# A change to a kernel

A Trainium2 kernel in Tile. Each change is traced through the code before it is run; then its result is given, and at the end why.

## The inputs

From the reference program:

~~~python
D_MODEL = 1024
BATCH = 1
SEQ = 1024
DEPTH = 2
GRID_W = 64
N_MIXERS = 2
NA_HEADS = 16
NA_HEAD_DIM = D_MODEL // NA_HEADS
NA_KH = 8
NA_KW = 16
DA_HEADS = 8
DA_HEAD_DIM = D_MODEL // (2 * DA_HEADS)
Q_BLOCK = 128
T5_BUCKETS = 32
T5_MAX_DIST = 128
D_FF = 2816
CONV_WIDTH = 3
PLE_DIM = 256
N_NORMS = 5
N_A_LAYERS = (DEPTH + 1) // 2
N_B_LAYERS = DEPTH // 2
EPS = 1e-6
kernel_name = "hybrid_natten_diffattn_convglu_encoder"
_drawn_inputs = setup_inputs
def setup_inputs(seed: int = 0) -> dict:
    key = jax.random.key(seed)
    ks = jax.random.split(key, 20)
    f32 = jnp.float32
    D, F = D_MODEL, D_FF
    nrm = lambda k, s: jax.random.normal(k, s, f32)
    return {
        'x': nrm(ks[0], (BATCH, SEQ, D)),
        'p': nrm(ks[1], (DEPTH, BATCH, SEQ, PLE_DIM)),
        'norm_g': 1.0 + 0.05 * nrm(ks[2], (DEPTH, N_NORMS, D)),
        'na_w_qkv': nrm(ks[3], (N_A_LAYERS, D, 3 * D)) * D ** -0.5,
        'na_rpb': 0.1 * nrm(ks[4], (N_A_LAYERS, NA_HEADS, 2 * NA_KH - 1, 2 * NA_KW - 1)),
        'na_w_o': nrm(ks[5], (N_A_LAYERS, D, D)) * D ** -0.5,
        'da_w_qkv': nrm(ks[6], (N_B_LAYERS, D, 3 * D)) * D ** -0.5,
        'da_lambda': 0.1 * nrm(ks[7], (N_B_LAYERS, 4, DA_HEAD_DIM)),
        'da_subln_g': 1.0 + 0.05 * nrm(ks[8], (N_B_LAYERS, 2 * DA_HEAD_DIM)),
        'da_w_o': nrm(ks[9], (N_B_LAYERS, D, D)) * D ** -0.5,
        't5_table': 0.1 * nrm(ks[10], (T5_BUCKETS, DA_HEADS)),
        'ffn_w_in': nrm(ks[11], (DEPTH, D, 2 * F)) * D ** -0.5,
        'ffn_conv_w': nrm(ks[12], (DEPTH, CONV_WIDTH, F)) * CONV_WIDTH ** -0.5,
        'ffn_conv_b': 0.02 * nrm(ks[13], (DEPTH, F)),
        'ffn_w_out': nrm(ks[14], (DEPTH, F, D)) * F ** -0.5,
        'ple_w_gate': nrm(ks[15], (DEPTH, D, D)) * D ** -0.5,
        'ple_w_proj': nrm(ks[16], (DEPTH, PLE_DIM, D)) * PLE_DIM ** -0.5,
    }
def setup_inputs(seed=0):
    import zlib
    import numpy as np
    out = dict(_drawn_inputs(seed))
    spreads = {}
    factors = {'t5_table': 3.679, 'ffn_conv_b': 3.834}
    for name, (base, spread) in spreads.items():
        noise = np.random.default_rng([zlib.crc32(name.encode()), seed]).standard_normal(out[name].shape)
        drawn = base * np.exp(spread * noise) if base else spread * noise
        out[name] = __import__('jax').numpy.asarray(drawn.astype(out[name].dtype))
    for name, factor in factors.items():
        out[name] = (out[name] * factor).astype(out[name].dtype)
    return out
~~~

## The kernel

This version passes the check below. Parts that the changes do not touch are left out, as marked.

~~~python
import math
from contextlib import ExitStack
import concourse.bass as bass
import concourse.tile as tile
from concourse import mybir
from concourse._compat import with_exitstack
F32 = mybir.dt.float32
F32R = mybir.dt.float32r
AF = mybir.ActivationFunctionType
ALU = mybir.AluOpType
PSUM = bass.MemoryType.PSUM
DRAM = bass.MemoryType.DRAM
P = 128
D = 1024
SEQ = 1024
NT = SEQ // P
KT = D // P
ROWS = 16
NB = 8
CI = 8
KEYS = 3 * P
N_HEADS = 16
D_HEADS = 8
FT = 22
PK = 2
EPS = 1e-6
LAMBDA_INIT = 0.8 - 0.6 * math.exp(-0.3)
RPITCH = 31
CW = 31 * RPITCH
RW = 1440
FW = 2 * SEQ - 1
TW = FW - P + 1
BIG = 1e30
class Trunk:
    def __init__(self, ctx, tc, ins, out, taps=None):
        self.ctx, self.tc, self.nc = ctx, tc, tc.nc
        self.i, self.out, self.taps = ins, out, taps or {}
        pool = lambda name, bufs, **k: ctx.enter_context(tc.tile_pool(name=name, bufs=bufs, reuse_waits="tile", **k))
        self.const = pool("const", 1)
        self.small = pool("small", 4)
        self.raw = pool("raw", 3)
        self.ws = pool("ws", 4)
        self.r1 = pool("r1", 4)
        self.r2 = pool("r2", 4)
        self.pj = pool("pj", 2, space=PSUM)
        self.tr = pool("tr", 2, space=PSUM)
        self.dram = pool("dram", 1, space=DRAM)
        self.n = 0
    def uid(self, s):
        self.n += 1
        return f"{s}_{self.n}"
    def page(self, pool, tag, shape=(P, D), dt=F32, **k):
        return pool.tile(list(shape), dt, tag=tag, name=self.uid(tag), **k)
    def col(self, tag):
        return self.small.tile([P, 1], F32, tag=tag, name=self.uid(tag))
    def bank(self, pool=None):
        return (pool or self.tr).tile([P, 512], F32, tag="b1", name=self.uid("b1"))
    def scratch(self, name, shape):
        if name in self.taps:
            return self.taps[name]
        return self.dram.tile(list(shape), F32, tag=name, name=name)
    def split(self, src, hi, lo, scale=None):
        nc = self.nc
        if scale is None:
            nc.scalar.activation(hi, src, AF.Copy)
            nc.vector.tensor_tensor(out=lo, in0=src, in1=hi.bitcast(F32), op=ALU.subtract)
        else:
            nc.scalar.activation(hi, src, AF.Copy, scale=scale)
            nc.vector.scalar_tensor_tensor(
                out=lo, in0=src, scalar=scale, in1=hi.bitcast(F32), op0=ALU.mult, op1=ALU.subtract
            )
    def load_split(self, src, shape=(P, D), dst=None, scale=None):
        raw = self.page(self.raw, "raw", shape)
        self.nc.sync.dma_start(raw, src)
        if dst is None:
            hi, lo = self.page(self.ws, "ws", shape, F32R), self.page(self.ws, "ws", shape, F32R)
        else:
# ... lines 78 to 88 stand in the diff
        nc.scalar.activation(junk, src, AF.Square, scale=scale, accum_out=ss)
        return self.rstd_of(ss, width)
    def rstd_of(self, ss, width):
        nc = self.nc
        nc.vector.tensor_scalar(out=ss, in0=ss, scalar1=1.0 / width, scalar2=EPS, op0=ALU.mult, op1=ALU.add)
        nc.gpsimd.tensor_tensor(out=ss, in0=ss, in1=self.mhalf, op=ALU.pow)
        return ss
    def normed(self, x, h, g=None, tag="ss"):
        r = self.rstd(x, h, D, tag=tag)
        if g is None:
            self.nc.vector.tensor_scalar_mul(h, x, r)
        else:
            self.nc.vector.scalar_tensor_tensor(out=h, in0=x, scalar=r, in1=g, op0=ALU.mult, op1=ALU.mult)
    def transposed(self, h, put, pool=None, groups=(0, 1)):
        for g in groups:
            t = self.bank(pool)
            for k in range(4):
# ... lines 106 to 113 stand in the diff
        if blocked:
            return ap.rearrange("(r c i) d -> c r i d", r=ROWS, c=NB)[t]
        return ap[t * P : t * P + P]
    def constants(self):
        nc, c = self.nc, self.const
        self.ident = c.tile([P, P], F32, tag="ident", name="ident")
        nc.sync.dma_start(self.ident, self.i["c_ident"])
        self.mhalf = c.tile([P, 1], F32, tag="mhalf", name="mhalf")
        nc.vector.memset(self.mhalf, -0.5)
    def late_constants(self):
        nc, c = self.nc, self.const
        self.convw = c.tile([P, 2, 4, FT], F32, tag="convw", name="convw")
        nc.sync.dma_start(self.convw, self.i["conv"])
        self.g4 = c.tile([P, 2, KT], F32, tag="g4", name="g4")
        nc.sync.dma_start(self.g4, self.i["g4"])
        self.subg = c.tile([P, 1], F32, tag="subg", name="subg")
        nc.sync.dma_start(self.subg, self.i["subln"])
        nc.vector.tensor_scalar_mul(self.subg, self.subg, 1.0 - LAMBDA_INIT)
    def lam(self):
        nc, c = self.nc, self.const
        lam = self.page(self.raw, "raw", (P, 4, 64))
        nc.sync.dma_start(lam, self.i["da_lambda"].rearrange("a b -> (a b)").partition_broadcast(P).rearrange("p (a b) -> p a b", a=4))
        e = []
        for k in range(2):
            s = c.tile([P, 1], F32, tag=f"lams{k}", name=f"lams{k}")
            pr = self.page(self.raw, "raw", (P, 64))
            nc.vector.tensor_tensor_reduce(
                out=pr, in0=lam[:, 2 * k], in1=lam[:, 2 * k + 1], scale=1.0, scalar=0.0,
                op0=ALU.mult, op1=ALU.add, accum_out=s,
            )
            nc.scalar.activation(s, s, AF.Exp)
            e.append(s)
        self.neglam = c.tile([P, 1], F32, tag="neglam", name="neglam")
        nc.vector.scalar_tensor_tensor(
            out=self.neglam, in0=e[1], scalar=-LAMBDA_INIT, in1=e[0], op0=ALU.add, op1=ALU.subtract
        )
    def hT_pages(self, pool, tag):
        hi = [self.page(pool, tag, (P, 4, SEQ), F32R) for _ in range(2)]
        lo = [self.page(pool, tag, (P, 4, SEQ), F32R) for _ in range(2)]
        return hi, lo
    def put_hT(self, hT, t, unblock=False):
        def put(g, ps):
            hi, lo = hT[0][g], hT[1][g]
            if unblock:
                v = lambda a: a.rearrange("p k (r c i) -> p k r c i", r=ROWS, c=NB)[:, :, :, t, :]
                self.split(ps.rearrange("p k (r i) -> p k r i", r=ROWS), v(hi), v(lo))
            else:
                self.split(ps, hi[:, :, t * P : t * P + P], lo[:, :, t * P : t * P + P])
        return put
    def hT_of(self, hT, kt, sl):
        return hT[0][kt // 4][:, kt % 4, sl], hT[1][kt // 4][:, kt % 4, sl]
    def proj(self, w, hT, dst, tb, a=0, b=512):
        for kt in range(KT):
# ... lines 167 to 171 left out
    def project(self, w, hT, dst, tb, a=0, b=512):
        for _ in self.proj(w, hT, dst, tb, a, b):
            pass
    def wblock(self, src):
        return self.load_split(src, (P, KT, P))
    def first_weights(self, layer):
        W = self.i["qkv"][layer]
        return self.wblock(W[KT]), self.wblock(W[0]), []
    def qkv_stream(self, layer, hT, x, first, mid):
        nc = self.nc
        W = self.i["qkv"][layer]
        wk, wq, begun = first
        own = [slice(0, 64), slice(64, 128)]
        values = lambda: None
        for j in range(KT):
            A = self.page(self.r2, "r2", (P, 4, SEQ), F32R)
            B = self.page(self.r2, "r2", (P, 4, SEQ), F32R)
            Q, KH, KL = [A[:, 0], A[:, 1]], [A[:, 2], A[:, 3]], [B[:, 0], B[:, 1]]
            def keys(tb):
                s = slice(tb * 512, tb * 512 + 512)
                ps, a = begun.pop(0) if begun else (self.bank(self.pj), 0)
# ... lines 193 to 206 left out
            def queries(tb):
                s = slice(tb * 512, tb * 512 + 512)
                ps, a = begun.pop(0) if begun else (self.bank(self.pj), 0)
# ... lines 210 to 234 left out
            if layer == 0:
                v = B[:, 2:4].rearrange("p a (t m w) -> p (a t) m w", t=4, m=2)
                def put(g, t):
                    o, t = v[:, 4 * g : 4 * g + 4], t.rearrange("p k (m w) -> p k m w", m=2)
                    self.split(t, o[:, :, :, 0:64], o[:, :, :, 64:128])
            else:
                v = self.page(x, "v", (P, KT, P))
                def put(g, t):
                    nc.scalar.activation(v[:, 4 * g : 4 * g + 4], t, AF.Copy)
            vT = self.page(self.raw, "raw")
            for tb in range(2):
                ps = self.bank(self.pj)
# ... lines 247 to 264 left out
    def begin(self, stream):
        self.stream, self.qk, self.v, self.credit = stream, {}, {}, 0.0
# ... lines 267 to 278 left out
    def na_bias(self, x, h):
# ... lines 280 to 282 left out
        dst = bass.AP(f.tensor, f.offset + 8 * RPITCH, [[CI * RW + RPITCH, ROWS], [RW + 1, CI], [1, 465]])
        nc.sync.dma_start(dst, self.i["na_rpb"][h].partition_broadcast(P))
        S = self.page(x, "shift", (P, 16, RPITCH), bufs=1)
# ... lines 286 to 300 left out
        nc.scalar.activation(e, e, AF.Exp, bias=mn, scale=-1.0, accum_out=sm)
        return sm
    def na_scores(self, x, n):
        nc = self.nc
        mm = nc.tensor.matmul
# ... lines 306 to 309 left out
        E = self.page(x, "E", (P, 2, KEYS))
        first = []
# ... lines 312 to 331 left out
    def na_turn(self, x, n, g):
        E, first, blocks = self.chunk[n][:3]
        if g == 0:
            self.chunk[n] += tuple(self.page(x, a, (P, 6 * P), F32R, bufs=3) for a in ("Ahi", "Alo"))
        hi, lo = self.chunk[n][3:]
# ... lines 337 to 343 left out
    def na_values(self, x, n, oT):
# ... lines 345 to 347 left out
        _, _, blocks, hi, lo = self.chunk.pop(n)
# ... lines 349 to 352 left out
        for i, (kb, u, w, at) in enumerate(steps):
# ... lines 354 to 369 left out
    def na(self, hT, oT, first, mid):
        nc = self.nc
        N = 4 * N_HEADS
        with self.tc.tile_pool(name="xa0", bufs=2, reuse_waits="tile") as x, \
# ... lines 374 to 405 left out
    def da_tables(self):
# ... lines 407 to 412 left out
        for c in range(4):
            s = slice(c * 512, min(c * 512 + 512, FW))
            ps = self.bank()[:D_HEADS, : s.stop - s.start]
# ... lines 416 to 419 left out
        W = FW + P
# ... lines 421 to 426 left out
    def da_scores(self, x, n, m):
        nc = self.nc
        mm = nc.tensor.matmul
# ... lines 430 to 436 left out
        for half in range(2):
# ... lines 438 to 467 left out
    def da_values(self, x, n):
        nc = self.nc
        V = self.v[2 * (n // NT)]
        _, r0, wT = self.chunk[n]
# ... lines 472 to 479 left out
    def da_out(self, x, n, oT):
# ... lines 481 to 483 left out
        tr = b[:, P : 2 * P]
# ... lines 485 to 494 left out
    def da(self, hT, oT, first, mid):
        N = NT * D_HEADS
        with self.tc.tile_pool(name="xa1", bufs=2, reuse_waits="tile") as x, \
# ... lines 498 to 524 left out
    def psum(self, name, bufs):
        return self.tc.tile_pool(name=self.uid("ps" + name), bufs=bufs, space=PSUM, reuse_waits="tile")
    def resident(self, pool, tag, src, scale=None, beside=None, at=KT):
        hi = [self.page(pool, tag, (P, 4, D), F32R) for _ in range(2)]
        lo = [self.page(pool, tag, (P, 4, D), F32R) for _ in range(2)]
        for kt in range(KT):
            if kt == at:
                beside()
            self.load_split(src[kt * P : kt * P + P], dst=(hi[kt // 4][:, kt % 4], lo[kt // 4][:, kt % 4]),
                            scale=None if scale is None else scale[:, kt : kt + 1])
        return [(hi[kt // 4][:, kt % 4], lo[kt // 4][:, kt % 4]) for kt in range(KT)]
    def times(self, out, sta, mov, first=True):
        for _ in self.times_steps(out, sta, mov, first):
            pass
    def times_steps(self, out, sta, mov, first=True, last=True):
        mm = self.nc.tensor.matmul
        n = len(sta)
        for k, ((sh, sl), (wh, wl)) in enumerate(zip(sta, mov)):
            for z, (a, b) in enumerate(((sh, wh), (sh, wl), (sl, wh))):
                for half in range(len(out)):
                    w = slice(half * 512, half * 512 + 512)
                    mm(out[half], a, b[:, w], start=first and k + z == 0, stop=last and k == n - 1 and z == 2)
                if z == 0:
                    yield
            yield
    def out_part(self, layer, t):
        raw = self.page(self.raw, "raw", (P, KT - 1, P))
        self.nc.sync.dma_start(raw, self.oT[layer][: KT - 1, :, t * P : t * P + P].rearrange("j p t -> p j t"))
        hi, lo = self.page(self.ws, "ws", (P, KT, P), F32R), self.page(self.ws, "ws", (P, KT, P), F32R)
        self.split(raw, hi[:, : KT - 1], lo[:, : KT - 1])
        return hi, lo
    def first_out(self, layer):
        src = self.i[("na_w_o", "da_w_o")[layer]]
        parts = []
        self.W = self.resident(self.r1, "r1", src, None, lambda: parts.extend(self.out_part(layer, 0)), (5, 7)[layer])
        hi, lo = parts
        m = [self.bank(self.pj), self.bank(self.pj)]
# ... lines 562 to 573 stand in the diff
                self.split(last[:, t * P : t * P + P], hi[:, KT - 1], lo[:, KT - 1])
# ... lines 575 to 587 stand in the diff
                else:
                    m = pm.tile([P, D], F32, tag="m", name=self.uid("m"))
                    m = [m[:, :512], m[:, 512:]]
                    self.times(m, part, W)
                ss = [self.col("ss"), self.col("sy")]
                for half in range(2):
                    nc.scalar.activation(h[:, half * 512 : half * 512 + 512], m[half], AF.Square, accum_out=ss[half])
                nc.vector.tensor_tensor(out=ss[0], in0=ss[0], in1=ss[1], op=ALU.add)
                r = self.rstd_of(ss[0], D)
# ... lines 597 to 693 stand in the diff
            f = f_acc[t]
            xi = self.page(self.raw, "raw")
            nc.sync.dma_start(xi, x1[rows[t]])
            h[t] = self.page(x, "h", bufs=2)
            r = self.rstd(f, h[t], D)
            nc.vector.scalar_tensor_tensor(out=f, in0=f, scalar=r, in1=g3, op0=ALU.mult, op1=ALU.mult)
            nc.vector.tensor_tensor(out=f, in0=f, in1=xi, op=ALU.add)
            self.normed(f, h[t])
        def turn(t):
            hi, lo = part[t] = [self.page(self.ws, "ws", (P, KT, P), F32R) for _ in range(2)]
            self.transposed(h[t], lambda g, ps: self.split(ps, hi[:, 4 * g : 4 * g + 4], lo[:, 4 * g : 4 * g + 4]))
        def gate(t, o):
            f = f_acc[t]
            e[t] = self.page(self.raw, "raw")
            nc.sync.dma_start(e[t], self.pp[layer][rows[t]])
            for w in (slice(0, 512), slice(512, D)) if last and t == NT - 1 else (slice(0, D),):
                nc.scalar.activation(o[:, w], o[:, w], AF.Sigmoid)
                nc.vector.tensor_tensor(out=e[t][:, w], in0=e[t][:, w], in1=o[:, w], op=ALU.mult)
                nc.vector.tensor_tensor(out=f[:, w], in0=f[:, w], in1=e[t][:, w], op=ALU.add)
                nc.sync.dma_start(x3[rows[t]][:, w], f[:, w])
            if not last:
                self.normed(f, e[t], g0, tag="sx")
        def to_next(t, groups=(0, 1)):
            self.transposed(e[t], self.put_hT(hT, t), self.pj if t < NT - 2 else None, groups)
# ... lines 718 to 727 stand in the diff
                o = pg.tile([P, D], F32, tag="g", name=self.uid("g"))
                hi, lo = part[t]
                sta = [(hi[:, k], lo[:, k]) for k in range(KT)]
                if last and t == NT - 1:
                    for half in (slice(0, 512), slice(512, D)):
                        self.times((o[:, half],), sta, [(a[:, half], b[:, half]) for a, b in W])
                else:
                    self.times((o[:, :512], o[:, 512:]), sta, W)
                gate(t, o)
                if t + 2 < NT:
# ... lines 738 to 744 stand in the diff
        b = self.page(self.r2, "r2", (P, 2, 2, D), F32R)
        for k in range(2):
            rows = slice(k * P, k * P + P)
            self.load_split(self.i["pT"][layer][rows], dst=(a[:, k, 0], a[:, k, 1]))
            self.load_split(self.i["ple_w_proj"][layer][rows], dst=(b[:, k, 0], b[:, k, 1]))
        yield
        for t in range(NT):
            s = slice(t * P, t * P + P)
            e = self.page(self.ws, "ws")
            for half in range(2):
                w = slice(half * 512, half * 512 + 512)
                o = self.bank(self.pj)
                for k in range(2):
                    self.mm3(o, (a[:, k, 0, s], a[:, k, 1, s]), (b[:, k, 0, w], b[:, k, 1, w]), k == 0, k == 1)
                    yield
                nc.scalar.activation(e[:, w], o, AF.Copy)
            nc.sync.dma_start(self.pp[layer][s], e)
    def enter(self, hT):
        nc = self.nc
        hs = [self.page(self.r2, "r2", (P, 4, D)) for _ in range(2)]
        with self.tc.tile_pool(name="xe", bufs=1, reuse_waits="tile") as x:
            turn = lambda u, groups=(0, 1): self.transposed(hs[u // 4][:, u % 4], self.put_hT(hT, u), groups=groups)
            begun = []
            def begin(w):
                ps = self.bank(self.pj)
                self.project(w, hT, ps, 0, 0, 256)
                begun.append((ps, 256))
            for t in range(NT):
                xi = self.page(x, "x", bufs=NT)
                nc.sync.dma_start(xi, self.rows_of(self.i["x"], t, True))
                if t == 0:
                    g0 = self.bcast(x, "g0", self.i["norm_g"][0, 0])
                h = hs[t // 4][:, t % 4]
                self.normed(xi, h, g0)
                if t == 1:
                    wk, wq, _ = self.first_weights(0)
                if t == 3:
                    turn(0), turn(1), begin(wk), turn(2), begin(wq), turn(3)
            first = wk, wq, begun
        def mid(k):
            turn(4 + k // 2, (k % 2,))
        return first, mid
    def run(self):
        i = self.i
        self.oT = [self.scratch(f"oT{n}", (KT, P, SEQ)) for n in range(2)]
        x1 = [self.scratch(f"x1_{n}", (SEQ, D)) for n in range(2)]
# ... lines 791 to 796 stand in the diff
        self.late_constants()
        for n in range(2):
# ... lines 799 to 811 stand in the diff
    with tc.manual_schedule(engines={mybir.EngineType.PE}):
        trunk.run()
def lay_out(x, p, norm_g, na_w_qkv, na_rpb, na_w_o, da_w_qkv, da_lambda, da_subln_g, da_w_o, t5_table,
            ffn_w_in, ffn_conv_w, ffn_conv_b, ffn_w_out, ple_w_gate, ple_w_proj):
    import numpy as np
    def blocks(w):
        L, K, N = w.shape
        return w.reshape(L, K // P, P, N // P, P).transpose(0, 3, 2, 1, 4)
    r, ci = np.arange(ROWS)[:, None, None, None], np.arange(CI)[None, :, None, None]
    rk, kc = np.arange(ROWS)[None, None, :, None], np.arange(3 * CI)[None, None, None, :]
    r0 = np.clip(r - 4, 0, ROWS - 8)
    row_ok = (rk >= r0) & (rk < r0 + 8)
    mid = row_ok & (kc >= ci) & (kc < ci + 16)
    edge = np.broadcast_to(row_ok, (ROWS, CI, ROWS, 16))
    by_block = lambda a: a.reshape(P, ROWS, -1, CI).transpose(0, 2, 1, 3).reshape(P, -1)
    ok = np.concatenate([by_block(mid), by_block(edge), by_block(edge)], 1)
    d = np.arange(-(SEQ - 1), SEQ)
    b = np.searchsorted([1, 2, 3, 4, 5, 6, 7, 8, 12, 16, 23, 32, 46, 64, 91], np.abs(d), side="right")
    b = b + 16 * (d > 0)
    return {
        "x": x[0],
        "pT": p[:, 0].transpose(0, 2, 1),
        "norm_g": norm_g,
        "g4": norm_g[:, 4].reshape(2, KT, P).transpose(2, 0, 1),
# ... lines 836 to 842 left out
        "w_in": blocks(ffn_w_in),
        "conv": np.concatenate([ffn_conv_w, ffn_conv_b[:, None]], 1).reshape(2, 4, FT, P).transpose(3, 0, 1, 2),
        "ffn_w_out": ffn_w_out,
        "ple_w_gate": ple_w_gate,
# ... lines 847 to 851 left out
def kernel(**inputs):
    import numpy as np
    import concourse.bacc as bacc
    from concourse.bass_utils import run_bass_kernel_spmd
# ... lines 856 to 863 left out
~~~

## The check

Each version is built for the chip and then run in the instruction-level simulator with its race detector on. The run must end, and the outputs must be finite and agree with the reference within bounds. A version can fail by a data race, a semaphore race, a deadlock, NaN or inf, wrong values, a read of memory that it has not written, or a refusal by the build. The simulator fills memory that was never written with NaN and refuses most reads of bytes that still belong to an earlier tile. Tile gives a tile its slot at its first write; tiles of one tag take their slots in the order in which the code first writes them, while other ready work may be reordered; a deadlock over slots is found when the kernel is built. The race detector takes semaphore waits and drains, with what follows from them, as order. Queue order serves between TensorE's matmuls and transposes, except in the row-tile case below; on another engine it does not order a compute instruction's write after an earlier compute instruction's read, whatever the distance. It also counts as data races, when nothing orders them, two engines on one PSUM bank and 32-partition quadrant, reads included; two matmuls from different row tiles of one tiling mode into one bank and quadrant; and two Pool instructions in which different Q7 cores both read or both write the same 16 partitions, the cores being counted from each operand's start partition. A wait on an engine's compute instruction covers its earlier compute instructions. Most reads of SBUF or PSUM bytes last written under another tensor's name are refused, padding included.

## Change 1, to the kernel above

~~~diff
--- before.py
+++ after.py
@@ -78,11 +78,11 @@
             hi, lo = dst
         self.split(raw, hi, lo, scale)
         return hi, lo
-    def mm3(self, out, sta, mov, first, last):
+    def mm3(self, out, sta, mov, first, last, onto=False):
         mm = self.nc.tensor.matmul
-        mm(out, sta[0], mov[0], start=first, stop=False)
-        mm(out, sta[0], mov[1], start=False, stop=False)
-        mm(out, sta[1], mov[0], start=False, stop=last)
+        mm(out, sta[0], mov[0], start=first, stop=False, skip_group_check=onto)
+        mm(out, sta[0], mov[1], start=False, stop=False, skip_group_check=onto)
+        mm(out, sta[1], mov[0], start=False, stop=last, skip_group_check=onto)
     def rstd(self, src, junk, width, scale=1.0, tag="ss"):
         nc = self.nc
         ss = self.col(tag)
@@ -106,8 +106,8 @@
                 c = (4 * g + k) * P
                 self.nc.tensor.transpose(t[:, k * P : k * P + P], h[:, c : c + P], self.ident)
             put(g, t.rearrange("p (k t) -> p k t", k=4))
-    def bcast(self, pool, tag, row):
-        t = self.page(pool, tag)
+    def bcast(self, pool, tag, row, **k):
+        t = self.page(pool, tag, **k)
         self.nc.sync.dma_start(t, row.partition_broadcast(P))
         return t
     def rows_of(self, ap, t, blocked):
@@ -562,12 +562,14 @@
         yield
         yield from self.times_steps(m, [(hi[:, k], lo[:, k]) for k in range(KT - 1)], self.W[: KT - 1], last=False)
         self.out0 = hi, lo, m
-    def mix_out(self, layer, x_in, x1, beside):
-        nc = self.nc
-        hT = self.hT_pages(self.r2, "r2")
+    def mix_out(self, layer, x_in, x1, begin):
+        nc = self.nc
+        sub = ALU.subtract
+        X = {k: self.page(self.r2, "r2", (P, 2, 4, 512), F32R) for k in ("B11", "T2", "B21", "T1")}
         with self.tc.tile_pool(name=f"xb{layer}", bufs=2, reuse_waits="tile") as x, self.psum("m", 2) as pm:
-            g1 = self.bcast(x, "g1", self.i["norm_g"][layer, 1])
-            g2 = self.bcast(x, "g2", self.i["norm_g"][layer, 2])
+            g1 = self.bcast(x, "g1", self.i["norm_g"][layer, 1], bufs=1)
+            g2 = self.bcast(x, "g2", self.i["norm_g"][layer, 2], bufs=1)
+            b12, b21, b22 = (self.page(x, k, (P, 4, 512), bufs=1) for k in ("B12", "B21", "B22"))
             W, last = self.W, self.opage
             def load(t):
                 hi, lo = self.out0[:2] if t == 0 else self.out_part(layer, t)
@@ -575,13 +577,44 @@
                 xi = self.page(x, "x")
                 nc.sync.dma_start(xi, self.rows_of(x_in, t, layer == 0))
                 return hi, lo, xi
+            def of(a, t):
+                if layer == 0:
+                    return a.rearrange("p k (r c i) -> p k r c i", r=ROWS, c=NB // 2)[:, :, :, t % 4, :]
+                return a[:, :, t % 4 * P : t % 4 * P + P]
+            def both(k, t):
+                hi, lo = X[k][:, 0], X[k][:, 1]
+                return of(hi, t), of(lo, t)
+            tt = nc.vector.tensor_tensor
+            def put(t):
+                def of_group(g, ps):
+                    if layer == 0:
+                        ps = ps.rearrange("p k (r i) -> p k r i", r=ROWS)
+                    if t < 4:
+                        hi, lo = both(("B11", "B21")[g], t)
+                        nc.scalar.activation(hi, ps, AF.Copy)
+                        tt(out=lo, in0=ps, in1=hi.bitcast(F32), op=sub)
+                        if g == 1:
+                            nc.scalar.activation(of(b21, t), ps, AF.Copy)
+                    elif g == 0:
+                        hi, lo = both("B11", t)
+                        tt(out=of(b12, t), in0=ps, in1=hi.bitcast(F32), op=sub)
+                        tt(out=of(b12, t), in0=of(b12, t), in1=lo.bitcast(F32), op=sub)
+                        self.split(of(b12, t), *both("T1", t))
+                    else:
+                        nc.scalar.activation(of(b22, t), ps, AF.Copy)
+                        tt(out=of(b12, t), in0=of(b22, t), in1=of(b12, t), op=sub)
+                        self.split(of(b12, t), *both("T2", t))
+                        on = nc.gpsimd.tensor_tensor
+                        on(out=of(b21, t), in0=of(b21, t), in1=of(b12, t), op=sub)
+                        for a in both("B11", t):
+                            on(out=of(b12, t), in0=of(b12, t), in1=a.bitcast(F32), op=sub)
+                return of_group
             ready = [load(0), load(1)]
             hs = []
             for t in range(NT):
                 hi, lo, xi = ready.pop(0)
                 part = [(hi[:, k], lo[:, k]) for k in range(KT)]
                 h = self.page(x, "h")
-                y = self.page(x, "y")
                 if t == 0:
                     m = self.out0[2]
                     self.times(m, part[KT - 1 :], W[KT - 1 :], first=False)
@@ -597,97 +630,220 @@
                 for half in range(2):
                     w = slice(half * 512, half * 512 + 512)
                     nc.vector.scalar_tensor_tensor(
-                        out=y[:, w], in0=m[half], scalar=r, in1=g1[:, w], op0=ALU.mult, op1=ALU.mult
+                        out=h[:, w], in0=m[half], scalar=r, in1=g1[:, w], op0=ALU.mult, op1=ALU.mult
                     )
-                nc.vector.tensor_tensor(out=y, in0=y, in1=xi, op=ALU.add)
-                nc.sync.dma_start(self.rows_of(x1, t, layer == 0), y)
-                self.normed(y, h, g2)
+                nc.vector.tensor_tensor(out=xi, in0=h, in1=xi, op=ALU.add)
+                nc.sync.dma_start(self.rows_of(x1, t, layer == 0), xi)
+                self.normed(xi, h, g2)
                 hs.append(h)
                 if t + 2 < NT:
                     ready.append(load(t + 2))
                 if t > 0:
-                    self.transposed(hs[t - 1], self.put_hT(hT, t - 1, unblock=layer == 0))
-            beside = beside(hT)
-            next(beside)
-            self.transposed(hs[-1], self.put_hT(hT, NT - 1, unblock=layer == 0))
-            next(beside)
-        return hT
-    def first_gate(self, layer, hT):
-        w = self.wblock(self.i["w_in"][layer][0])
-        g = [self.bank(self.pj), self.bank(self.pj)]
-        if layer == 0:
-            cut = [(tb, slice(8 * tb, 8 * tb + 8), c) for c in (slice(0, 6 * CI), slice(6 * CI, 8 * CI)) for tb in range(2)]
-            rows = lambda a: a.rearrange("p (r c) -> p r c", c=NB * CI)
-            views = [(rows(g[tb])[:, :, c], lambda a, r=r, c=c: rows(a)[:, r, c]) for tb, r, c in cut]
-        else:
-            cut = [(0, 0, 512), (1, 0, 256), (1, 256, 512)]
-            views = [(g[tb][:, a:b], lambda t, a=a + 512 * tb, b=b + 512 * tb: t[:, a:b]) for tb, a, b in cut]
-        self.gate0 = w, g
-        for i, (dst, at) in enumerate(views):
-            if i == 2:
-                yield
-            for kt in range(KT):
-                mov = [at(half[kt // 4][:, kt % 4]) for half in hT]
-                self.mm3(dst, (w[0][:, kt, :], w[1][:, kt, :]), mov, kt == 0, kt == KT - 1)
+                    self.transposed(hs[t - 1], put(t - 1))
+            begin(layer, X)
+            self.transposed(hs[-1], put(NT - 1))
+            for k, a in (("T3", b12), ("B22", b22), ("T4", b21)):
+                X[k] = self.page(self.r1, "r1", (P, 2, 4, 512), F32R)
+                self.split(a, X[k][:, 0], X[k][:, 1])
+        return X
+    def weights_of(self, layer, f):
+        raw = []
+        for b in (f, FT + f):
+            w = self.page(self.raw, "raw", (P, KT, P))
+            self.nc.sync.dma_start(w, self.i["w_in"][layer][b])
+            raw += [w[:, :4], w[:, 4:]]
+        return dict(zip(("A11", "A12", "A21", "A22"), raw))
+    def operand(self, src, pool=None):
+        o = self.page(self.ws, "ws", (P, 2, 4, P), F32R) if pool is None else self.page(pool, "wa", (P, 2, 4, P), F32R, bufs=5)
+        self.split(src, o[:, 0], o[:, 1])
+        return o
+    def product(self, ps, o, X, first):
+        for k in range(4):
+            self.mm3(ps, (o[:, 0, k], o[:, 1, k]), (X[:, 0, k], X[:, 1, k]), first and k == 0, k == 3, not first)
+    def gate_begun(self, layer, X):
+        A = [self.weights_of(layer, 0), None]
+        o = [[self.operand(A[0]["A11"]), self.operand(A[0]["A12"])]]
+        A[1] = self.weights_of(layer, 1)
+        o.append([self.operand(A[1]["A11"]), self.operand(A[1]["A12"])])
+        self.begun = []
+        self.spare = self.page(self.r1, "r1", (P, 8, 512))
+        for f in range(2):
+            ps, p1 = self.bank(self.pj), self.spare[:, 4 + f]
+            self.product(ps, o[f][0], X["B11"], True)
+            self.nc.scalar.activation(p1, ps, AF.Copy)
+            self.begun.append((A[f], ps, p1))
+        for f in range(2):
+            self.product(self.begun[f][1], o[f][1], X["B21"], False)
+    def gated(self, layer, X, spill):
+        nc = self.nc
+        sub, add = ALU.subtract, ALU.add
+        cw = lambda k, f: self.convw[:, layer, k, f : f + 1]
+        S, Z = self.spare[:, :4].rearrange("p s (k n) -> p s k n", k=4), self.spare[:, 4:]
+        def halves(c):
+            if layer == 0:
+                v = c.rearrange("p (r h j) -> p h r j", r=ROWS, h=2)
+                return [v[:, n] for n in range(2)]
+            return [c[:, :512], c[:, 512:]]
+        def wide(a):
+            return a.rearrange("p (r j) -> p r j", r=ROWS) if layer == 0 else a
+        def taps(c, g, n, f):
+            def tap(out, src, k):
+                nc.vector.scalar_tensor_tensor(out=out, in0=src, scalar=cw(k, f), in1=out, op0=ALU.mult, op1=add)
+            if layer == 1:
+                if n == 0:
+                    tap(c[:, 1:513], g, 0)
+                    tap(c[:, 0:511], g[:, 1:512], 2)
+                else:
+                    tap(c[:, 513:1024], g[:, 0:511], 0)
+                    tap(c[:, 511:1023], g, 2)
+                return
+            rows = lambda a, k: a.rearrange("p (r j) -> p r j", j=k)
+            if n == 0:
+                tap(rows(c, 64)[:, :, 1:33], rows(g, 32), 0)
+                tap(rows(c, 64)[:, 0, 0:31], rows(g, 32)[:, 0, 1:32], 2)
+                tap(rows(c[:, 63:1023], 64)[:, :, 0:32], rows(g, 32)[:, 1:], 2)
+            else:
+                tap(rows(c[:, 33:993], 64)[:, :, 0:32], rows(g, 32)[:, :15], 0)
+                tap(rows(c, 64)[:, 15, 33:64], rows(g, 32)[:, 15, 0:31], 0)
+                tap(rows(c, 64)[:, :, 31:63], rows(g, 32), 2)
+        with self.tc.tile_pool(name=f"xd{layer}", bufs=1, reuse_waits="tile") as y, \
+             self.psum("c", 2) as pc:
+            for f in range(FT):
+                A, pa, p1 = self.begun[f] if f < 2 else (self.weights_of(layer, f), None, None)
+                if pa is None:
+                    o1 = self.operand(A["A11"])
+                tt = nc.gpsimd.tensor_tensor
+                tt(out=S[:, 0], in0=A["A21"], in1=A["A22"], op=add)
+                tt(out=S[:, 1], in0=S[:, 0], in1=A["A11"], op=sub)
+                tt(out=S[:, 2], in0=A["A11"], in1=A["A21"], op=sub)
+                tt(out=S[:, 3], in0=A["A12"], in1=S[:, 1], op=sub)
+                wa = lambda src: self.operand(src, y)
+                s2 = wa(S[:, 1])
+                if pa is None:
+                    o2 = self.operand(A["A12"])
+                s1, s3, s4, a22 = wa(S[:, 0]), self.operand(S[:, 2]), wa(S[:, 3]), wa(A["A22"])
+                pcf = self.bank(pc)
+                if pa is None:
+                    pa, p1 = self.bank(self.pj), self.page(y, "p1", (P, 512), bufs=2)
+                    self.product(pa, o1, X["B11"], True)
+                    nc.scalar.activation(p1, pa, AF.Copy)
+                    self.product(pcf, s2, X["T2"], True)
+                    self.product(pa, o2, X["B21"], False)
+                else:
+                    self.product(pcf, s2, X["T2"], True)
+                u = self.page(y, "u", (P, 512), bufs=2)
+                nc.vector.tensor_tensor(out=u, in0=pcf, in1=p1, op=add)
+                pb = self.bank()
+                self.product(pb, s1, X["T1"], True)
+                c5 = self.page(y, "c5", (P, 512))
+                nc.scalar.activation(c5, pb, AF.Copy)
+                self.product(pcf, s3, X["T3"], False)
+                v = self.page(y, "v")
+                nc.vector.tensor_tensor(out=v[:, 512:], in0=pcf, in1=p1, op=add)
+                nc.gpsimd.tensor_tensor(out=v[:, 512:], in0=v[:, 512:], in1=c5, op=add)
+                self.product(pb, s4, X["B22"], False)
+                nc.vector.tensor_tensor(out=u, in0=pb, in1=u, op=add)
+                self.product(pcf, a22, X["T4"], False)
+                nc.vector.tensor_tensor(out=v[:, :512], in0=pcf, in1=p1, op=add)
+                c = self.page(y, "cv", bufs=3)
+                gate = [pa, u]
+                for n in range(2):
+                    nc.scalar.activation(halves(c)[n], wide(gate[n]), AF.Identity, bias=cw(3, f), scale=cw(1, f))
+                for n in range(2):
+                    taps(c, gate[n], n, f)
+                nc.scalar.activation(c, c, AF.Gelu_apprx_tanh)
+                for n in (1, 0):
+                    nc.vector.tensor_tensor(
+                        out=halves(c)[n], in0=halves(c)[n], in1=wide(v[:, 512 * n : 512 * n + 512]), op=ALU.mult
+                    )
+                if f % 2 == 0:
+                    even = c
+                    continue
+                p, t1, t2 = f // 2, slice(0, 512), slice(512, 1024)
+                tt = nc.vector.tensor_tensor
+                nc.sync.dma_start(spill["A11"][p], even[:, t1])
+                nc.sync.dma_start(spill["A12"][p], c[:, t1])
+                nc.sync.dma_start(spill["A22"][p], c[:, t2])
+                tt(out=Z[:, 0], in0=even[:, t2], in1=c[:, t2], op=add)
+                tt(out=Z[:, 1], in0=Z[:, 0], in1=even[:, t1], op=sub)
+                tt(out=Z[:, 2], in0=even[:, t1], in1=even[:, t2], op=sub)
+                tt(out=Z[:, 3], in0=c[:, t1], in1=Z[:, 1], op=sub)
+                for n, k in enumerate(("S1", "S2", "S3", "S4")):
+                    nc.sync.dma_start(spill[k][p], Z[:, n])
+    def mixed(self, layer, f_acc, spill, ps):
+        nc = self.nc
+        sub, add = ALU.subtract, ALU.add
+        NP = FT // 2
+        w = self.i["ffn_w_out"][layer].rearrange("(n k p) d -> p n k d", k=2, p=P)
+        pages = [self.page(self.r2, "r2", (P, 2, 4, 512)) for _ in range(4)]
+        rings = [self.page(self.r1, "r1", (P, 2, 2, 2, 512), F32R) for _ in range(2)]
+        pages += [self.page(self.r1, "r1", (P, 2, 4, 512)) for _ in range(2)]
+        loaded = set()
+        self.turns = 0
+        def quadrant(n, q):
+            c = min(2, NP - 2 * n)
+            if (n, q) not in loaded:
+                loaded.add((n, q))
+                src = w[:, 2 * n : 2 * n + c, q // 2, q % 2 * 512 : q % 2 * 512 + 512]
+                nc.sync.dma_start(pages[n][:, :c, q], src)
+            return pages[n][:, :c, q]
+        def product(ps, key, mov, first):
+            for n in range((NP + 1) // 2):
+                c = min(2, NP - 2 * n)
+                at = self.turns % 2
+                self.turns += 1
+                raw = self.page(self.raw, "raw", (P, 2, 512))
+                nc.sync.dma_start(raw[:, :c], spill[key][2 * n : 2 * n + c].rearrange("n p t -> p n t"))
+                sta, b = rings[0][:, at], rings[1][:, at]
+                self.split(raw[:, :c], sta[:, 0, :c], sta[:, 1, :c])
+                self.split(mov(n), b[:, 0, :c], b[:, 1, :c])
+                for i in range(c):
+                    for t in range(4):
+                        s = slice(t * P, t * P + P)
+                        self.mm3(ps[t], (sta[:, 0, i, s], sta[:, 1, i, s]), (b[:, 0, i], b[:, 1, i]),
+                                 first and n + i == 0, 2 * n + i == NP - 1, not first)
+                    yield
+        def over(n, q, a, b):
+            out = quadrant(n, q)
+            nc.vector.tensor_tensor(out=out, in0=quadrant(n, a), in1=quadrant(n, b), op=sub)
+            return out
+        def whole(*a):
+            for _ in product(*a):
+                pass
+        one, two = [self.bank(ps) for _ in range(4)], [self.bank(k) for k in (self.pj, self.pj, self.tr, self.tr)]
+        c11, c12 = [f_acc[t][:, :512] for t in range(4)], [f_acc[t][:, 512:] for t in range(4)]
+        c21, c22 = [f_acc[t][:, :512] for t in range(4, 8)], [f_acc[t][:, 512:] for t in range(4, 8)]
+        whole(one, "A11", lambda n: quadrant(n, 0), True)
+        for t in range(4):
+            nc.scalar.activation(c21[t], one[t], AF.Copy)
+        whole(one, "A12", lambda n: quadrant(n, 2), False)
+        for t in range(4):
+            nc.scalar.activation(c11[t], one[t], AF.Copy)
+        whole(two, "S1", lambda n: over(n, 0, 1, 0), True)
+        for t in range(4):
+            nc.scalar.activation(c22[t], two[t], AF.Copy)
+        whole(two, "S4", lambda n: quadrant(n, 3), False)
+        for t in range(4):
+            nc.vector.tensor_tensor(out=c12[t], in0=two[t], in1=c21[t], op=add)
+            nc.gpsimd.tensor_tensor(out=c22[t], in0=c22[t], in1=c21[t], op=add)
+        one = [self.bank(ps) for _ in range(4)]
+        whole(one, "S2", lambda n: over(n, 0, 3, 0), True)
+        for t in range(4):
+            nc.vector.tensor_tensor(out=c12[t], in0=one[t], in1=c12[t], op=add)
+        whole(one, "S3", lambda n: over(n, 1, 3, 1), False)
+        for t in range(4):
+            nc.vector.tensor_tensor(out=c22[t], in0=one[t], in1=c22[t], op=add)
         yield
-    def channel(self, layer, hT, f_acc, x):
-        nc = self.nc
-        win, wout = self.i["w_in"][layer], self.i["ffn_w_out"][layer]
-        cw = lambda k, f: self.convw[:, layer, k, f : f + 1]
-        before = None
-        with self.psum("f", 2) as pf:
-            def add(ch, act, wo):
-                W = [(wo[:, 2 * u], wo[:, 2 * u + 1]) for u in range(PK)]
-                for t in range(NT):
-                    o = pf.tile([P, D], F32, tag="f", name=self.uid("f"))
-                    s = slice(t * P, t * P + P)
-                    self.times((o[:, :512], o[:, 512:]), [(act[:, 2 * u, s], act[:, 2 * u + 1, s]) for u in range(PK)], W)
-                    if ch == 0:
-                        nc.scalar.activation(f_acc[t], o, AF.Copy)
-                    else:
-                        nc.vector.tensor_tensor(out=f_acc[t], in0=f_acc[t], in1=o, op=ALU.add)
-            for ch in range(FT // PK):
-                act = self.page(self.r1, "r1", (P, 4, SEQ), F32R)
-                wo = self.page(self.r1, "r1", (P, 4, D), F32R)
-                for u in range(PK):
-                    f = PK * ch + u
-                    if f == 0:
-                        w, g = self.gate0
-                    else:
-                        w = self.wblock(win[f])
-                        g = [self.bank(self.pj), self.bank(self.pj)]
-                        self.project(w, hT, g[0], 0)
-                        self.project(w, hT, g[1], 1)
-                    c = self.page(x, "cv")
-                    for tb in range(2):
-                        nc.scalar.activation(
-                            c[:, tb * 512 : tb * 512 + 512], g[tb], AF.Identity, bias=cw(3, f), scale=cw(1, f)
-                        )
-                    for k, o0, o1, tb, i0 in ((0, 1, 513, 0, 0), (0, 513, 1024, 1, 0), (2, 0, 511, 0, 1), (2, 511, 1023, 1, 0)):
-                        nc.vector.scalar_tensor_tensor(
-                            out=c[:, o0:o1], in0=g[tb][:, i0 : i0 + o1 - o0], scalar=cw(k, f), in1=c[:, o0:o1],
-                            op0=ALU.mult, op1=ALU.add,
-                        )
-                    nc.scalar.activation(c, c, AF.Gelu_apprx_tanh)
-                    w = self.wblock(win[FT + f])
-                    v = [self.bank(), self.bank()]
-                    for tb in range(2):
-                        s = slice(tb * 512, tb * 512 + 512)
-                        self.project(w, hT, v[tb], tb)
-                        nc.vector.tensor_tensor(out=c[:, s], in0=c[:, s], in1=v[tb], op=ALU.mult)
-                    self.split(c, act[:, 2 * u], act[:, 2 * u + 1])
-                    self.load_split(wout[f * P : f * P + P], dst=(wo[:, 2 * u], wo[:, 2 * u + 1]))
-                if before is not None:
-                    add(*before)
-                before = ch, act, wo
-            add(*before)
-    def embed(self, layer, f_acc, x, x1, x3):
+        yield from product(one, "A22", lambda n: over(n, 2, 2, 0), False)
+        for t in range(4):
+            nc.vector.tensor_tensor(out=c21[t], in0=one[t], in1=c21[t], op=add)
+    def embed(self, layer, f_acc, x, x1, x3, product):
         nc = self.nc
         last = layer == 1
+        next(product)
         hT = None if last else self.hT_pages(self.r1, "r1")
         g3 = self.bcast(x, "g3", self.i["norm_g"][layer, 3])
         g0 = None if last else self.bcast(x, "g0", self.i["norm_g"][layer + 1, 0])
-        W = self.resident(self.r2, "r2", self.i["ple_w_gate"][layer], self.g4[:, layer])
         rows = [slice(t * P, t * P + P) for t in range(NT)]
         h, part, e = [None] * NT, [None] * NT, [None] * NT
         def residual(t):
@@ -718,10 +874,14 @@
         def mid(k):
             if k >= KT - 2:
                 to_next(NT - 1, (k - KT + 2,))
+        residual(0)
+        residual(1)
+        for n, _ in enumerate(product):
+            if n == 3:
+                turn(0)
+        W = self.resident(self.r2, "r2", self.i["ple_w_gate"][layer], self.g4[:, layer])
+        yield
         with self.psum("g", 2) as pg:
-            residual(0)
-            residual(1)
-            turn(0)
             for t in range(NT):
                 if t + 1 < NT:
                     turn(t + 1)
@@ -738,7 +898,7 @@
                     residual(t + 2)
                 if t > 0 and not last:
                     to_next(t - 1)
-        return hT, mid
+        yield hT, mid
     def embeddings(self, layer):
         nc = self.nc
         a = self.page(self.r2, "r2", (P, 2, 2, SEQ), F32R)
@@ -791,6 +951,7 @@
         self.pp = [self.scratch(f"pp{n}", (SEQ, D)) for n in range(2)]
         x3 = [self.scratch("x3", (SEQ, D)), self.out]
         x_in = [i["x"], x3[0]]
+        spill = {k: self.scratch(f"spill{k}", (FT // 2, P, 512)) for k in ("A11", "A12", "A22", "S1", "S2", "S3", "S4")}
         hT = self.hT_pages(self.r1, "r1")
         self.constants()
         first, mid = self.enter(hT)
@@ -799,13 +960,15 @@
             if n == 1:
                 first = self.first_weights(1)
             (self.na, self.da)[n](hT, self.oT[n], first, mid)
-            hT = self.mix_out(n, x_in[n], x1[n], lambda hT: self.first_gate(n, hT))
-            with self.tc.tile_pool(name=f"xc{n}", bufs=1, reuse_waits="tile") as x:
+            X = self.mix_out(n, x_in[n], x1[n], self.gate_begun)
+            self.gated(n, X, spill)
+            with self.tc.tile_pool(name=f"xc{n}", bufs=1, reuse_waits="tile") as x, \
+                 self.tc.tile_pool(name=f"xe{n}", bufs=1, reuse_waits="tile") as y:
                 f_acc = [x.tile([P, D], F32, tag=f"f{t}", name=self.uid("facc")) for t in range(NT)]
-                with self.tc.tile_pool(name=f"xd{n}", bufs=2, reuse_waits="tile") as y:
-                    self.channel(n, hT, f_acc, y)
-                with self.tc.tile_pool(name=f"xe{n}", bufs=1, reuse_waits="tile") as y:
-                    hT, mid = self.embed(n, f_acc, y, x1[n], x3[n])
+                with self.psum("o", 4) as po:
+                    begun = self.embed(n, f_acc, y, x1[n], x3[n], self.mixed(n, f_acc, spill, po))
+                    next(begun)
+                hT, mid = next(begun)
 @with_exitstack
 def trunk_kernel(ctx, tc, ins, out, taps=None):
     trunk = Trunk(ctx, tc, ins, out, taps)
~~~

### Trace

1. Hunks in order. `mm3` gains `onto`, passed as `skip_group_check`. `bcast` takes keywords. `mix_out` replaces `hT` by r2 pages B11, T2, B21, T1, SBUF tiles b12, b21, b22, and three later r1 pages; `y` goes. `first_gate` and `channel` go. New: `weights_of`, `operand`, `product`, `gate_begun`, `gated` (raw, ws, r1 `spare`, pools xd and psum c, pj, tr, DRAM spill), `mixed` (r2, r1, raw, psum o, pj, tr, DRAM spill). `embed` becomes a generator. `run` adds `spill` and drives the `embed` generator, which drives `mixed`.

2. Is the first algebra right? `weights_of` gives A11, A12 (gate, K halves) and A21, A22 (value). Winograd needs S1=A21+A22, S2=S1-A11, S3=A11-A21, S4=A12-S2: the four Pool lines give exactly these. On the token side, for t>=4, b12 = ps - hi - lo = B12-B11 = T1. Then `in0=of(b22, t), in1=of(b12, t)` gives T2=B22-T1, and b21 becomes B21-T2, which is -T4. Finally b12 minus B11's hi and lo is T2-B11 = B22-B12 = T3. The later splits name these T3, B22, T4 correctly.

3. Outputs of one f. pa = A11·B11 + A12·B21 = C11. u = P6+P1, then plus (P5+P3) from pb: C12. pcf after s3 is P6+P7, so v[512:] = P1+P6+P7+P5 = C22. After a22 with the negated T4, v[:512] = C21. p1 is copied before the second product changes pa, and c5 before s4 changes pb.

4. Does accumulating after a read work? `product(..., False)` issues `start=False` everywhere. Each tile is `[P, 512]` fp32, one whole bank. The Trainium skill's PSUM page says bits stay set until another first matmul clears that bank and quadrant, and that a synchronised read midway is allowed. No other group enters the bank while the tile lives, so addition holds.

5. Token order in layer 0. `of` puts column r*32+(t%4)*8+i: half 0 is grid columns 0..31, half 1 columns 32..63. `halves(c)` uses r*64+h*32+j, the natural order. Taps at n=0: g[r,j] goes to 64r+j+1; g[0,1:32] goes to 0..30; rows 1..15 go to 63+64r'+j, which is 64(r'+1)+j-1. At n=1: 33+64r+j for r<15, row 15 separately for 31 elements, and 31+j backwards. All 1024 neighbours are met once. Layer 1's four slices equal the removed ones. c ends natural, so `even[:, t1]` is tokens 0..511.

6. Second product. Rows `(n k p)` pair even f with k=0 and odd with k=1, matching `even` and `c`. Z0..Z3 are S1, S2, S3, S4 of [even t1, c t1; even t2, c t2]. Quadrants: q0=B11, q1=B12, q2=B21, q3=B22. `over(n,0,1,0)`=T1, `over(n,0,3,0)`=T2, `over(n,1,3,1)`=T3, `over(n,2,2,0)`=-T4. Order matters: q0 is read as B11 by A11 first, and q1 is still B12 when T3 is made. c12 = P5+P3+P1, then +P6; c22 = P5+P1, then +P6+P7; c21 = P1+P6+P7-P4. Start only at n=i=0; stop at 2*5+0=10. Right.

7. Four raw pages in `gate_begun` against three slots: deadlock? A0 takes two, A1's gate the third, and A1's value page waits until A0's gate page is released. Its readers are the first operands and the S1..S3 Pool lines of f=0. Those need only A0 and `spare`. A1's value page is read first at f=1, and `o[1]` comes from the gate page. No DMA is needed in between for f=0's operands, so a blocked sync queue holds nothing that is needed. No cycle.

8. Other slots. r1: `spare`, T3, B22, T4 follow W's four pages, whose last reader is the t=7 matmul, earlier on PE. ws: `gate_begun` takes four, with t=7's pair read before on PE; each later f takes o1, o2, s3 from four. wa: s2, s1, s4, a22 from five. cv: three for even, odd, next. In `mixed`, r1 holds two rings and two pages, r2 four pages, all after `gated`. `hT` on r1 in `embed` is first written by `to_next`, after the product ends; W on r2 comes after the product too.

9. PSUM: pj 2 + tr 2 + m 4 = 8; then c 2; then o 4 = 8; g (4) opens only after psum o closes, since the bare `yield` in `embed` lies before `with self.psum("g", 2)`. `two` takes pj and tr; its last reader is the c12 line, before `turn(0)` wants tr. The second `next(begun)` returns the tuple.

10. SBUF space. xb: g1, g2 4096 each; b12, b21, b22 8192 each; x and h 8192 each: 49152 bytes. xd: 20480+4096+4096+2048+4096+12288=47104. The earlier layer-0 embed stage held xc 32768 plus g3, g0, two h = 16384: also 49152, with the same const, small, raw, ws, r1 and r2 beneath. No new tag enters those pools, and every new page fits their old sizes, so the peak does not rise.

11. Are the bytes there before each read? B11 and B21 get columns for t=0..3 by iteration 4; `begin` runs after t=7. `residual(0)` and `residual(1)` run before c21 is final, but need only c11 and c12 of f_acc[0] and [1], finished by the S2 line. Z is `spare[:, 4:]`, overlapping p1 of f=0,1: it is first written at the end of f=1, after the v lines read p1, and Tile tracks the tile. Spill is DRAM tiles, written at all eleven p and tracked.

12. Operand rules. Every new Pool operand is SBUF, partition 0 start, so cores match. Each new VectorE line has at most one PSUM input: pcf with p1, pb with u, one[t] with f_acc. ACT and DVE both read `ps` and `pa`; Tile serialises two engines on one bank. In `mix_out`, h serves as Square junk, then normalised value, then junk again, each a tracked overlap; xi is stored and thereafter only read.

13. Precision: the extra sums are fp32 and every factor is still split hi/lo in three matmuls, so the error growth is modest. The left-out lines of attention and `first_out` do not appear to use what was removed. Riskiest access is Z over p1 in `spare`, closed by `p, t1, t2 = f // 2, ...` following f=1's v lines; next is the fourth raw page, closed in step 7. No fault was met; the forecast is a pass, with builder slot and space behaviour the remaining doubt.

Verdict before the run: it passes the check (chance of passing: 82 in 100).

### Result

The version passed the check. It also gave the right result on a Trainium2 chip.

## Why change 1 passed

A near version deadlocked:

~~~text
DeadlockException: Deadlock detected!
Tile r2_1610_10164 (needed by I-10185, InstActivation from kernel.py::68) is waiting for a slot of tag 'r2' of pool 'r2' (bufs=4); all of that tag's slots are held by r2_1549_9059, r2_1550_9060, r2_1609_10163, r2_1611_10165.
Tile raw_1620_10195 (needed by I-10196, InstDMACopy from kernel.py::74) is waiting for a slot of tag 'raw' of pool 'raw' (bufs=3); all of that tag's slots are held by raw_1617_10183, raw_1618_10187, raw_1619_10191.
If the tiles on a line above must be live at the same time, raise bufs= for their tag or give some of them another tag.
  line 1023, in kernel: with tile.TileContext(nc, schedule_with_timeline_sim=True) as tc:
~~~

From that version to this one (the hunks that bear on the fault; 7 others are left out):

~~~diff
--- before.py
+++ after.py
@@ -814,26 +814,26 @@
         c11, c12 = [f_acc[t][:, :512] for t in range(4)], [f_acc[t][:, 512:] for t in range(4)]
         c21, c22 = [f_acc[t][:, :512] for t in range(4, 8)], [f_acc[t][:, 512:] for t in range(4, 8)]
-        whole(one, "A11", lambda n: quadrant(n, 0), True, False)
+        whole(one, "A11", lambda n: quadrant(n, 0), True)
         for t in range(4):
             nc.scalar.activation(c21[t], one[t], AF.Copy)
-        whole(one, "A12", lambda n: quadrant(n, 2), False, True)
+        whole(one, "A12", lambda n: quadrant(n, 2), False)
         for t in range(4):
             nc.scalar.activation(c11[t], one[t], AF.Copy)
-        whole(two, "S1", lambda n: over(n, 0, 1, 0), True, False)
+        whole(two, "S1", lambda n: over(n, 0, 1, 0), True)
         for t in range(4):
             nc.scalar.activation(c22[t], two[t], AF.Copy)
-        whole(two, "S4", lambda n: quadrant(n, 3), False, True)
+        whole(two, "S4", lambda n: quadrant(n, 3), False)
         for t in range(4):
             nc.vector.tensor_tensor(out=c12[t], in0=two[t], in1=c21[t], op=add)
             nc.gpsimd.tensor_tensor(out=c22[t], in0=c22[t], in1=c21[t], op=add)
         one = [self.bank(ps) for _ in range(4)]
-        whole(one, "S2", lambda n: over(n, 0, 3, 0), True, False)
+        whole(one, "S2", lambda n: over(n, 0, 3, 0), True)
         for t in range(4):
             nc.vector.tensor_tensor(out=c12[t], in0=one[t], in1=c12[t], op=add)
-        whole(one, "S3", lambda n: over(n, 1, 3, 1), False, False)
+        whole(one, "S3", lambda n: over(n, 1, 3, 1), False)
         for t in range(4):
             nc.vector.tensor_tensor(out=c22[t], in0=one[t], in1=c22[t], op=add)
         yield
-        yield from product(one, "A22", lambda n: over(n, 2, 2, 0), False, True)
+        yield from product(one, "A22", lambda n: over(n, 2, 2, 0), False)
         for t in range(4):
             nc.vector.tensor_tensor(out=c21[t], in0=one[t], in1=c21[t], op=add)
@@ -845,5 +845,4 @@
         g3 = self.bcast(x, "g3", self.i["norm_g"][layer, 3])
         g0 = None if last else self.bcast(x, "g0", self.i["norm_g"][layer + 1, 0])
-        W = self.resident(self.r2, "r2", self.i["ple_w_gate"][layer], self.g4[:, layer])
         rows = [slice(t * P, t * P + P) for t in range(NT)]
         h, part, e = [None] * NT, [None] * NT, [None] * NT
~~~

The easiest place to break is slot turnover in `embed`. `next(product)` stops at the bare `yield` in `mixed`, with the A22 product still to come. That product loads a `raw` tile per turn and reads `pages` by `over(n, 2, 2, 0)`; four of those pages are r2 slots.

The passing version writes `W = self.resident(self.r2, ...)` after the loop `for n, _ in enumerate(product)`. The gate weights' loads then follow A22's loads in `raw`, and their pages follow its last reads.

The near version had that line before the loop. Line 68 of the message is the scaled activation in `split`, which in the printed code only this `resident` call reaches, so r2_1610 is a gate-weight page, and r2_1609 and r2_1611 are the first hi and lo pages. In the printed layer-0 code the first gate-weight page is named 62 after `pages[0]`, so r2_1549 and r2_1550 are `pages[2]` and `pages[3]`. Its second hi page, r2_1610, waits for a slot. By the same count raw_1617 to raw_1619 are its inputs for kt 4 to 6, held until that page exists, with raw_1620, for kt 7, waiting behind them. A22's `raw` tiles come later in code order, so the old pages cannot be finished.

The deciding rule is the stated one, that tiles of one tag are first written in code order; the message shows the full slots. The other two old slots can come free first: A22's first two `over` lines and the splits of `mov(n)` need no `raw` tile, and `rings` holds two turns, while the third turn waits for matmuls that need `raw`. The other printed edits, which drop the last argument of the `whole` and `product` calls, and the 7 hunks left out are not tested apart (not run).

The trace in hindsight. Step 8 decided it, with "W on r2 comes after the product too"; it did not follow the `raw` side, and step 13 ranked Z over p1 as the riskiest access instead.

Step 7's "S1..S3 Pool lines" holds by the index of `S`, not by the names of step 2: the gate page holds A11 and A12, so the lines writing `S[:, 1]`, `S[:, 2]` and `S[:, 3]` read it, that is S2, S3 and S4. All need only f=0's weights, so its conclusion stands.

Step 5 is false in "All 1024 neighbours": each outer tap makes 1023 updates, 512+480+31 and 31+480+512.

The result settles step 13's doubt on builder slots and space. Step 13 on attention rested on left-out lines.

To carry over. When a product is split around a generator's `yield`, check that no page of the same tags, written in code before the product's remaining loads and reads, needs those for its slot or its release (`xi` of `residual`, in `raw`, does not); here both `r2` and `raw` had to be followed.
